# A change to a kernel

A Trainium2 kernel in Tile. Each change is traced through the code before it is run; then its result is given, and at the end why.

## The inputs

From the reference program:

~~~python
D_MODEL = 1024
BATCH = 1
SEQ = 256
DEPTH = 2
EPS = 1e-6
HEAD_DIM = 64
ATTN_PATTERNS = ((128, 1), (512, 4), (2048, 16))
N_ATTN_GROUPS = 3
HEADS_PER_GROUP = 8
N_ATTN_HEADS = N_ATTN_GROUPS * HEADS_PER_GROUP
ATTN_WIDTH = N_ATTN_HEADS * HEAD_DIM
ATTN_OUT_WIDTH = HEADS_PER_GROUP * HEAD_DIM
ROPE_THETA = 10000.0
SSD_WIDTH = 2 * D_MODEL
SSD_HEAD_DIM = 64
SSD_HEADS = SSD_WIDTH // SSD_HEAD_DIM
SSD_GROUPS = 8
SSD_HEADS_PER_GROUP = SSD_HEADS // SSD_GROUPS
SSD_STATE = 128
SSD_CHUNK = 128
SSD_CONV = 4
SSD_XBC_WIDTH = SSD_WIDTH + 2 * SSD_GROUPS * SSD_STATE
LRU_BLOCKS = 16
LRU_BLOCK_WIDTH = 80
LRU_WIDTH = LRU_BLOCKS * LRU_BLOCK_WIDTH
LRU_CONV = 4
LRU_C = 8.0
N_BRANCHES = 3
IN_SPLITS = (ATTN_WIDTH, ATTN_WIDTH, ATTN_WIDTH, SSD_WIDTH, SSD_XBC_WIDTH, SSD_HEADS,
             LRU_WIDTH, LRU_WIDTH, N_BRANCHES * D_MODEL)
IN_COLS = sum(IN_SPLITS)
MOE_GROUPS = 4
EXPERTS_PER_GROUP = 8
N_EXPERTS = MOE_GROUPS * EXPERTS_PER_GROUP
TOP_K = 2
~~~

The reference program's inputs, by name, type and shape:

~~~text
x: float32 [1, 256, 1024]
c: float32 [1, 1024]
positions: int32 [1, 256]
ada_w: float32 [2, 1024, 6144]
ada_b: float32 [2, 6144]
norm1_g: float32 [2, 1024]
norm2_g: float32 [2, 1024]
w_in: float32 [2, 1024, 16416]
ssd_conv_w: float32 [2, 4, 4096]
ssd_conv_b: float32 [2, 4096]
ssd_dt_bias: float32 [2, 32]
ssd_a_log: float32 [2, 32]
ssd_d: float32 [2, 32]
ssd_norm_g: float32 [2, 2048]
lru_conv_w: float32 [2, 4, 1280]
lru_conv_b: float32 [2, 1280]
lru_w_r: float32 [2, 16, 80, 80]
lru_b_r: float32 [2, 1280]
lru_w_i: float32 [2, 16, 80, 80]
lru_b_i: float32 [2, 1280]
lru_lambda: float32 [2, 1280]
w_br_attn: float32 [2, 512, 1024]
w_br_ssd: float32 [2, 2048, 1024]
w_br_lru: float32 [2, 1280, 1024]
w_out: float32 [2, 1024, 1024]
router_wg: float32 [2, 1024, 4]
router_bg: float32 [2, 4]
router_we: float32 [2, 1024, 4, 8]
router_be: float32 [2, 4, 8]
exp_w_gate: float32 [2, 32, 1024, 512]
exp_w_up: float32 [2, 32, 1024, 512]
exp_w_down: float32 [2, 32, 512, 1024]
final_g: float32 [1024]
~~~

## The kernel

This version passes the check below. Parts that the changes do not touch are left out, as marked.

~~~python
import math
from collections import deque
from contextlib import ExitStack, nullcontext
import numpy as np
import concourse.bass as bass
import concourse.tile as tile
from concourse import mybir
F32 = mybir.dt.float32
F32R = mybir.dt.float32r
I32 = mybir.dt.int32
AF = mybir.ActivationFunctionType
OP = mybir.AluOpType
AX = mybir.AxisListType
DEPTH = 2
EPS = 1e-6
NEG = -1e30
CAP = 64
N_PAGES, N_HALF = 42, 11
DENSE, BRANCH, OUT, MOE = (4, 8), (99, 9), (99, 4), (99, 0)
IF_AT, MOE_IF, MOE_CLAIM, MOE_LAST = 8, 6, 7, 3
LEAD, OUT_LEAD = 4, 3
Q0, K0, V0, Z0, X0, DT0, LG0, LX0, MG0 = 0, 1536, 3072, 4608, 6656, 10752, 10784, 12064, 13344
def _chunks():
    ch = []
    def put(kind, i, c0, n=512):
        ch.append((kind, i, [(c0, c0 + n)]))
    b0, c0 = X0 + 2048, X0 + 3072
    for s in range(2):
        put("B", s, b0 + 512 * s)
        put("C", s, c0 + 512 * s)
        put("X", 2 * s, X0 + 1024 * s)
        put("X", 2 * s + 1, X0 + 1024 * s + 512)
        for i in (2 * s, 2 * s + 1):
            put("z", i, Z0 + 512 * i)
    for g in range(3):
        put("v", g, V0 + 512 * g)
    for hp in range(4):
        for kind, base in (("q", Q0), ("k", K0)):
            ch.append((kind, hp, [(base + (8 * g + 2 * hp + j) * 64 + 32 * e, base + (8 * g + 2 * hp + j) * 64 + 32 * e + 32)
                                  for e in range(2) for g in range(3) for j in range(2)]))
    put("lx", 0, LX0)
    put("lx", 1, LX0 + 512)
    ch.append(("lxg", 0, [(LX0 + 1024, LX0 + 1280), (LG0, LG0 + 256)]))
    put("lg", 0, LG0 + 256)
    put("lg", 1, LG0 + 768)
    for b in (1, 0, 2):
        for n in range(2):
            put("m", (n, b), MG0 + 1024 * b + 512 * n)
    return ch
CHUNKS = _chunks()
CHUNK_W = [sum(hi - lo for lo, hi in pieces) for _, _, pieces in CHUNKS]
CHUNK_AT = [1024 * sum(CHUNK_W[:i]) for i in range(len(CHUNKS) + 1)]
def _straddles(i):
    return 0 < i < 10 and (128 * i) % 80 != 0
LRU_B = [0]
for _i in range(10):
    LRU_B.append(LRU_B[-1] + (4 if _straddles(_i) else 2))
_COLS = {}
_nc = 0
# ... lines 60 to 63 left out
NCOL = _nc
MODC = _COLS["cw"][0]
_CONST = {}
def _consts():
    i = np.arange(128)
    parts = []
    def put(name, a):
        off = sum(p.shape[1] for p in parts)
        _CONST[name] = (off, off + a.shape[1])
        parts.append(np.ascontiguousarray(a, dtype=np.float32))
    le = (i[:, None] <= i[None, :]).astype(np.float32)
    put("ident", np.eye(128))
    put("le", le)
    put("ones", np.ones((128, 1)))
    put("gt", 1.0 - le)
    put("sel", i[:, None] % 32 == 0)
    put("fold", i[:, None] % 32 == np.arange(32)[None, :])
    put("freq", np.broadcast_to((np.float32(10000.0) ** (-np.arange(32, dtype=np.float32) / np.float32(32)))[None],
                                (128, 32)))
    put("slot", np.broadcast_to(np.arange(1, CAP + 1, dtype=np.float32)[None], (128, CAP)))
    put("w4", np.broadcast_to(np.arange(4, 0, -1, dtype=np.float32)[None], (128, 4)))
    put("w8", np.broadcast_to(np.arange(8, 0, -1, dtype=np.float32)[None], (128, 8)))
    masks = []
    for dil, win in ((1, 128), (4, 512), (16, 2048)):
        d = 128 + i[:, None] - np.arange(256)[None, :]
        masks.append(np.where((d >= 0) & (d <= win) & (d % dil == 0), 0.0, NEG))
    put("mask", np.concatenate(masks, axis=1))
    return np.concatenate(parts, axis=1)
CONSTS = _consts()
EARLY = _CONST["mask"][0]
def bc(ap, shape):
    return ap.to_broadcast(shape)
class Pages:
    def __init__(self, pool, n):
        self.pool, self.n, self.live, self.on_free = pool, n, 0, None
    def get(self, shape, dtype, name):
        assert self.live < self.n, name
        self.live += 1
        return self.pool.tile(shape, dtype, name=name, tag="page")
    def free(self, n=1):
        self.live -= n
        if self.on_free:
            self.on_free()
class Ring:
    def __init__(self, nc, pages, loads):
        self.nc, self.pages, self.loads = nc, pages, deque(loads)
        self.ready = deque()
        self.reserve = 0
        self.ahead = 8
        pages.on_free = self.pump
        self.on = False
    def start(self):
        self.on = True
        self.pump()
    def pump(self):
        while self.on and self.loads and len(self.ready) < self.ahead and self.pages.live < self.pages.n - self.reserve:
            self.issue()
    def issue(self):
        shape, src = self.loads.popleft()
        t = self.pages.get(shape, F32, "w")
        self.last = self.nc.sync.dma_start(t, src).ins
        self.ready.append(t)
    def take(self):
        if not self.ready:
            self.issue()
        t = self.ready.popleft()
        self.pump()
        return t
class Side:
    def __init__(self):
        self.clock, self.threads = 0, []
    def add(self, gen):
        self.threads.append([self.clock, gen])
    def tick(self, most=3):
        self.clock += 1
        n = 0
        for t in list(self.threads):
            if n >= most:
                break
            if t[0] <= self.clock:
                n += 1
                try:
                    t[0] = self.clock + next(t[1])
                except StopIteration:
                    self.threads.remove(t)
    def drain(self, keep=0):
        while len(self.threads) > keep:
            self.tick(99)
def trunk(tc, a, out):
    nc = tc.nc
    ctx = ExitStack()
    with ctx:
        cpool = ctx.enter_context(tc.tile_pool(name="const", bufs=1))
        small = ctx.enter_context(tc.tile_pool(name="small", bufs=1))
        ppool = ctx.enter_context(tc.tile_pool(name="pages", bufs=N_PAGES))
        psum = ctx.enter_context(tc.tile_pool(name="ps", bufs=1, space=bass.MemoryType.PSUM))
        Trunk(tc, nc, a, out, cpool, small, ppool, psum).run()
class Trunk:
    def __init__(self, tc, nc, a, out, cpool, small, ppool, psum):
        self.tc, self.nc, self.a, self.out = tc, nc, a, out
        self.cpool, self.small, self.psum = cpool, small, psum
        self.pages = Pages(ppool, N_PAGES)
        self.side = Side()
        self.nsplit = 0
        self.on_pool = False
        self.table_op = None
    def const(self, name):
        lo, hi = _CONST[name]
        return self.cn[:, lo:hi]
    def col(self, l, name):
        lo, hi = _COLS[name]
        if lo < MODC:
            return self.modc[:, l, lo:hi]
        assert l == self.cols_of
        return self.cols[:, lo - MODC:hi - MODC]
    def k(self, shape, name, bufs=2, dtype=F32):
        return self.small.tile(shape, dtype, name=name, tag=name, bufs=bufs)
    def half(self, shape, name, dtype=F32):
        return self.small.tile(shape, dtype, name=name, tag="half", bufs=N_HALF)
    def warm(self, f, after):
        t = self.k([128, 1], "warm", 1)
        self.act(t, after, f, scale=0.0)
    def pm(self):
        t = self.psum.tile([128, 512], F32, name="pm", tag="pm", bufs=4)
        return t
    def ps(self):
        t = self.psum.tile([128, 512], F32, name="pside", tag="pside", bufs=4)
        return t
    def after(self, ins):
        return self.tc.issue_after(ins) if ins else nullcontext()
    def mm(self, o, l, r, start=True, stop=True):
        return self.nc.tensor.matmul(o, l, r, start=start, stop=stop, skip_group_check=True)
    def mm3(self, o, lh, ll, rh, rl, start, stop):
        self.mm(o, lh, rh, start, False)
        self.mm(o, lh, rl, False, False)
        self.mm(o, ll, rh, False, stop)
    def tr(self, o, i):
        self.nc.tensor.transpose(o, i, self.ident)
    def act(self, o, i, f, chain=False, **kw):
        if not chain and f in (AF.Copy, AF.Identity, AF.Square):
            self.nc.scalar.activation(out=o, in_=i, func=f, **kw)
            return
        with self.after(self.table_op):
            self.table_op = self.nc.scalar.activation(out=o, in_=i, func=f, **kw).ins
    def copy(self, o, i):
        self.nc.scalar.activation(out=o, in_=i, func=AF.Copy)
    def tt(self, o, x, y, op):
        self.nc.vector.tensor_tensor(out=o, in0=x, in1=y, op=op)
    def ts(self, o, x, s1, op0, s2=None, op1=None):
        if op1 is None:
            self.nc.vector.tensor_scalar(o, x, s1, None, op0=op0)
        else:
            self.nc.vector.tensor_scalar(o, x, s1, s2, op0=op0, op1=op1)
    def stt(self, o, x, s, y, op0, op1):
        self.nc.vector.scalar_tensor_tensor(out=o, in0=x, scalar=s, in1=y, op0=op0, op1=op1)
    def rmax(self, o, x):
        self.nc.vector.tensor_reduce(out=o, in_=x, axis=AX.X, op=OP.max)
    def rsum(self, o, x):
        self.nc.vector.tensor_reduce(out=o, in_=x, axis=AX.X, op=OP.add)
    def split_act(self, hi, lo, src):
        self.copy(hi, src)
        self.tt(lo, src, hi.bitcast(F32), OP.subtract)
    def run(self):
        nc, a = self.nc, self.a
        self.cn = self.cpool.tile([128, CONSTS.shape[1]], F32, name="cn")
        self.modc = self.cpool.tile([128, DEPTH, MODC], F32, name="modc")
        self.x = [self.pages.get([128, 1024], F32, f"x{b}") for b in range(2)]
        cT = self.cpool.tile([128, 8], F32, name="cT")
        pos = self.cpool.tile([128, 2], I32, name="pos")
# ... lines 233 to 240 left out
        self.eps = self.cpool.tile([128, 1], F32, name="eps")
        nc.vector.memset(self.eps, EPS)
        self.ler = self.cpool.tile([128, 128], F32R, name="ler")
        self.oner = self.cpool.tile([128, 1], F32R, name="oner")
        self.gtr = self.cpool.tile([128, 128], F32R, name="gtr")
        self.acol = [self.cpool.tile([128, 32], F32, name=f"acol{l}") for l in range(DEPTH)]
        ca = self.k([128, 8], "ca", 1)
        self.act(ca, cT, AF.Silu)
        self.c32 = self.cpool.tile([128, 8, 32], F32, name="c32")
# ... lines 250 to 266 left out
    def load_cols(self, l):
        self.cols = self.k([128, NCOL - MODC], "cols", 1)
        self.rows = self.k([128, 100], "rows", 1)
        self.nc.gpsimd.dma_start(self.cols, self.a["cols"][l])
        self.nc.gpsimd.dma_start(self.rows, self.a["rows"][l])
        self.cols_of = l
    def rope_tables(self, pos):
# ... lines 274 to 276 left out
        self.cos = self.cpool.tile([128, 2, 32], F32, name="cos")
        self.sin = self.cpool.tile([128, 2, 32], F32, name="sin")
        self.nsin = self.cpool.tile([128, 2, 32], F32, name="nsin")
# ... lines 280 to 297 left out
    def ada_job(self, l, n, kind, i):
        return Job(self, "ada", [([128, 2, 512], self.a["ada_w"][l, n, q]) for q in range(4)], (l, n, kind, i))
    def gate_page(self, l, i):
        g = self.gate[l, i] = self.pages.get([128, 1024], F32, "gate")
        src = self.a["ada_b"][l:l + 1, (2 + 3 * i) * 1024:(3 + 3 * i) * 1024]
        self.nc.gpsimd.dma_start(g, bass.AP(tensor=src.tensor, offset=src.offset, ap=[[0, 128], [1, 1024]]))
    def spread(self, p, row, start=True):
        self.mm(p, self.const("le")[0:1], row, start, True)
    def ada_finish(self, job):
# ... lines 307 to 328 left out
    def rstd(self, o, ss, n):
        self.act(o, ss, AF.Sqrt, scale=1.0 / n, bias=self.eps)
        self.nc.vector.reciprocal(o, o)
    def square(self, b, n, ss, junk):
        self.act(junk, self.x[b][:, 512 * n:512 * n + 512], AF.Square, accum_out=ss[:, n:n + 1])
        if n == 0:
            self.ts(ss[:, 0:1], ss[:, 0:1], 1.0 / 1024, OP.mult, EPS, OP.add)
    def rms(self, ss):
        r = self.k([128, 1], "rs", 4)
        self.act(r, ss[:, 1:2], AF.Sqrt, scale=1.0 / 1024, bias=ss[:, 0:1])
        self.nc.vector.reciprocal(r, r)
        return r
    def norm(self, b, junk):
        ss = self.k([128, 2], "ss", 4)
        for n in range(2):
            self.square(b, n, ss, junk[:, 512 * n:512 * n + 512])
        return self.rms(ss)
    def dense_claim(self):
        self.hT, self.hh, self.hl = [[self.pages.get([128, 4, 256], d, n) for h in range(2)]
                                     for n, d in (("hT", F32), ("hh", F32R), ("hl", F32R))]
    def dense_norm(self, l):
        self.dg = []
        for b in range(2):
            d = self.half([128, 128], "dg")
            self.ts(d, self.ident, self.norm(b, self.hh[b].rearrange("p k t -> p (k t)")), OP.mult)
            self.dg.append(d)
    def dense_x(self, h):
        for kp in (2 * h, 2 * h + 1):
            p = self.ps().rearrange("p (k t) -> p k t", k=2)
            for k in range(2):
                kc = 2 * kp + k
                for b in range(2):
                    self.mm(p[:, k, b * 128:(b + 1) * 128], self.x[b][:, kc * 128:(kc + 1) * 128], self.dg[b])
            self.dense_xT[kp] = p
    def dense_T(self, l, h):
        for i in range(2):
            s = slice(2 * i, 2 * i + 2)
            self.modulate(l, 0, 2 * h + i, self.dense_xT[2 * h + i])
            self.split_act(self.hh[h][:, s], self.hl[h][:, s], self.hT[h][:, s])
            self.prepare_to(2 * h + i + 1 if l else i + 1)
        self.pages.free()
    def modulate(self, l, which, kp, p):
        gs = self.acol[l][:, 16 * which:16 * which + 8]
        sh = self.acol[l][:, 16 * which + 8:16 * which + 16]
        for k in range(2):
            kc = 2 * kp + k
            o = self.hT[kc // 4][:, kc % 4]
            if k:
                self.act(o, p[:, k], AF.Identity, scale=gs[:, kc:kc + 1], bias=sh[:, kc:kc + 1])
            else:
                self.ts(o, p[:, k], gs[:, kc:kc + 1], OP.mult, sh[:, kc:kc + 1], OP.add)
    def x_T(self, kp, xn):
        p = self.ps().rearrange("p (k t) -> p k t", k=2)
        for k in range(2):
            kc = 2 * kp + k
            for b in range(2):
                self.tr(p[:, k, b * 128:(b + 1) * 128], xn[b][:, kc * 128:(kc + 1) * 128])
        return p
    def router_start(self, l):
        gs, sh = self.acol[l][:, 16:24], self.acol[l][:, 24:32]
        wr = self.k([128, 8, 36], "wr", 1)
        self.nc.gpsimd.dma_start(wr, self.a["w_router"][l])
        yield 1
        p = self.ps()
        for kc in range(8):
            self.mm(p[:, 0:36], bc(sh[:, kc:kc + 1], [128, 128]), wr[:, kc], kc == 0, kc == 7)
        self.rbias = self.k([128, 36], "rbias", 1)
        self.tt(self.rbias, p[:, 0:36], self.rows[:, 64:100], OP.add)
        self.tt(wr, wr, bc(gs[:, :, None], [128, 8, 36]), OP.mult)
        self.wr = wr
    def logits(self, n):
        if n == 0:
            self.lbank = self.pm()
        for kp in (2 * n, 2 * n + 1):
            p = self.x_T(kp, self.x)
            o = self.half([128, 2, 256], "xT")
            self.copy(o[:, 0], p[:, 0])
            self.nc.vector.tensor_copy(o[:, 1], p[:, 1])
            for k in range(2):
                kc = 2 * kp + k
                for b in range(2):
                    self.mm(self.lbank[:, b * 36:b * 36 + 36], o[:, k, b * 128:(b + 1) * 128], self.wr[:, kc], kc + b == 0, kc == 7)
    def layer_jobs(self, l):
# ... lines 412 to 445 left out
        B, C, X = ([(j, q) for q in range(4)] for j in (main[0], main[1], main[2]))
# ... lines 447 to 463 left out
    def layer(self, l, phases):
# ... lines 465 to 467 left out
        if l == 0:
            self.gate = {}
            E = mybir.EngineType
# ... lines 471 to 483 left out
    def begin(self, jobs, lead=LEAD):
        self.seq, self.split_to = jobs, 0
        self.prepare_to(lead)
    def prepare_to(self, n):
        while self.split_to < min(n, len(self.seq)):
            j, q = self.seq[self.split_to]
            if q is not None:
                j.prepare(q)
            self.split_to += 1
# ... lines 493 to 519 left out
        self.act(u, u, AF.Exp, scale=-1.0)
# ... lines 521 to 530 left out
    def layer_start(self, l):
        self.xbc, self.yT, self.merged, self.rot = {}, {}, {}, {}
        self.lx, self.lg, self.vt = {}, {}, {}
        self.attn_left = 4
        self.ssd_done, self.rz = 0, None
        self.dt = None
    def dt_start(self, l, bank):
        t = self.half([128, 256], "dtT")
        self.copy(t, bank[:, 0:256])
        self.side.add(self.dt_part(l, t))
# ... lines 541 to 569 left out
    def chunk_done(self, job):
        l, kind, i = job.arg
        B = job.banks
# ... lines 573 to 622 left out
    def conv(self, o, src, w, b):
        self.act(o, src, AF.Identity, scale=w[:, 3:4], bias=b)
        for s in (1, 2, 3):
            self.stt(o[:, s:], src[:, :256 - s], w[:, 3 - s:4 - s], o[:, s:], OP.mult, OP.add)
    def rope(self, src, b):
        o = self.half([128, 6, 2, 32], "rot")
        t = self.half([128, 6, 2, 32], "rott")
        s4 = src[:, 0:384].rearrange("p (e h f) -> p e h f", e=2, h=6)
        self.tt(o.rearrange("p h e f -> p e h f"), s4, bc(self.cos[:, b][:, None, None, :], [128, 2, 6, 32]), OP.mult)
        self.tt(t[:, :, 0], s4[:, 1], bc(self.nsin[:, b][:, None, :], [128, 6, 32]), OP.mult)
        self.tt(t[:, :, 1], s4[:, 0], bc(self.sin[:, b][:, None, :], [128, 6, 32]), OP.mult)
        self.tt(o, o, t, OP.add)
        return o
    def attn_pair(self, l, hp):
        yield 1
        T = {}
        for kind in "qk":
            T[kind] = self.pages.get([128, 3, 256], F32, kind + "T")
            rot = self.rot.pop((kind, hp))
            for b in range(2):
                p = self.ps()
                for g in range(3):
                    self.tr(p[:, g * 128:(g + 1) * 128], rot[b][:, 2 * g:2 * g + 2].rearrange("p j e f -> p (j e f)"))
                self.copy(T[kind][:, :, b * 128:(b + 1) * 128], p[:, 0:384].rearrange("p (g t) -> p g t", g=3))
        q, k = T["q"], T["k"]
        yield 1
        Pa = self.pages.get([128, 2, 384], F32, "Pa")
        Pb = [self.pages.get([128, 768], F32, "Pb") for j in range(2)]
        mx = self.k([128, 2, 2], "mx", 3)
        den = self.k([128, 2, 2], "den", 3)
        sl = [slice(64 * j, 64 * j + 64) for j in range(2)]
        pb = [self.ps(), self.ps()]
# ... lines 655 to 661 left out
        for gs in ((0, 1), (2,)):
            pb = [self.ps(), self.ps()]
            n, lo = 256 * len(gs), 256 * gs[0]
            for i, g in enumerate(gs):
                for j in range(2):
                    self.mm(pb[j][:, 256 * i:256 * i + 256], q[sl[j], g, 128:256], k[sl[j], g])
            for j in range(2):
                self.stt(Pb[j][:, lo:lo + n], pb[j][:, 0:n], 0.125, self.const("mask")[:, lo:lo + n], OP.mult, OP.add)
        self.pages.free(2)
        for j in range(2):
            self.rmax(mx[:, 1, j:j + 1], Pb[j])
        self.ts(mx, mx, -1.0, OP.mult)
        yield 1
        P = [[Pa[:, j], Pb[j]] for j in range(2)]
        for j in range(2):
            for b in range(2):
                self.act(P[j][b], P[j][b], AF.Exp, bias=mx[:, b, j:j + 1], accum_out=den[:, b, j:j + 1])
        self.nc.vector.reciprocal(den, den)
        for j in range(2):
            for b in range(2):
                self.ts(P[j][b], P[j][b], den[:, b, j:j + 1], OP.mult)
        yield 3
        if 0 not in self.rot:
            self.rot[0] = (self.pages.get([128, 4, 256], F32R, "yah"), self.pages.get([128, 4, 256], F32R, "yal"))
        py = self.ps()
        for g in range(3):
            t = self.pages.get([128, 2, 384], F32, "PT")
            for j in range(2):
                p = self.ps()
                self.tr(p[:, 0:128], Pa[:, j, g * 128:(g + 1) * 128])
                for c in range(2):
                    self.tr(p[:, 128 + 128 * c:256 + 128 * c], Pb[j][:, g * 256 + c * 128:g * 256 + c * 128 + 128])
                if j:
                    self.copy(t[:, j], p[:, 0:384])
                else:
                    self.nc.vector.tensor_copy(t[:, j], p[:, 0:384])
            v = self.vt[g]
            for c, o, s in ((0, py[:, 0:256], slice(0, 256)), (1, py[:, 128:256], slice(256, 384))):
                for j in range(2):
                    h = 2 * hp + j
                    self.mm(o[64 * j:64 * j + 64], v[:, c, 64 * h:64 * h + 64], t[:, j, s], g == 0 and c == 0, g == 2 and c == 1)
            self.pages.free()
        self.pages.free(3)
        hi, lo = self.rot[0]
        self.split_act(hi[:, hp], lo[:, hp], py[:, 0:256])
        self.attn_left -= 1
        if not self.attn_left:
            self.pages.free(3)
            self.yT[0] = ([hi], [lo])
    def ssd_groups(self, l, groups):
        yield 1
        while self.dt is None:
            yield 1
        for g in groups:
            yield from self.ssd_group(l, g)
        self.pages.free(2)
    def ssd_group(self, l, g):
        Bt = self.xbc["B", g // 4][:, g % 4]
        Ct = self.xbc["C", g // 4][:, g % 4]
        X = self.xbc["X", g // 2]
# ... lines 722 to 724 left out
        R = []
# ... lines 726 to 729 left out
        L = self.pages.get([128, 2, 4, 128], F32, "L")
        D = self.pages.get([128, 1024], F32, "D")
        self.nc.vector.memset(L[:, 0, 0, 0:1], 0.0)
        self.nc.vector.memset(D[:, 0:1], 0.0)
        cb = self.half([128, 3, 128], "cb")
        self.nc.vector.memset(cb[:, 0, 0:1], 0.0)
        pcb, pxt = self.ps(), self.ps()
        self.mm(pcb[:, 0:256], Bt[:, 0:128], Ct)
# ... lines 738 to 742 left out
        self.tt(cb[:, 0::2], pc[:, 0::2], bc(self.const("le")[:, None, :], [128, 2, 128]), OP.mult)
        self.copy(cb[:, 1], pc[:, 1])
        for c in range(2):
            p = self.ps()
            for i in range(2):
                self.mm(p, self.gtr, R[c][:, i].rearrange("p h l -> p (h l)"), i == 0, i == 1)
            self.act(L[:, c], p.rearrange("p (h l) -> p h l", h=4), AF.Exp)
        self.pages.free(2)
        xd = D[:, 0:512].rearrange("p (c h d) -> p c h d", c=2, h=4)
        x0 = D[:, 512:768].rearrange("p (h d) -> p h d", h=4)
        E = D[:, 768:1024].rearrange("p (j t) -> p j t", j=2)
# ... lines 754 to 776 left out
        self.tt(xt, xt, E, OP.add)
        self.pages.free(2)
        self.ssd_done += 1
    def gate_z(self, l, i, z):
        while self.ssd_done < 2 * i + 2:
            yield 1
        y = self.xbc["X", i]
        self.act(z, z, AF.Silu)
        self.tt(y, y, z, OP.mult)
        self.act(z, y, AF.Square)
        hi = self.pages.get([128, 4, 256], F32R, "yzh")
        lo = self.pages.get([128, 4, 256], F32R, "yzl")
        for t in range(4):
            c = self.col(l, "sn")[:, 4 * i + t:4 * i + t + 1]
            self.act(hi[:, t], y[:, t], AF.Copy, scale=c)
            self.stt(lo[:, t], y[:, t], c, hi[:, t].bitcast(F32), OP.mult, OP.subtract)
        if i == 0:
            self.nc.gpsimd.tensor_tensor(out=self.zsum, in0=z[:, 0:2], in1=z[:, 2:4], op=OP.add)
        else:
            for h in range(2):
                self.nc.gpsimd.tensor_tensor(out=self.zsum, in0=self.zsum, in1=z[:, 2 * h:2 * h + 2], op=OP.add)
        self.pages.free(2)
        hs, ls = self.zT
        hs.append(hi)
        ls.append(lo)
        if i == 3:
            self.yT[1] = self.zT
            yield 5
            rz = self.k([128, 2], "rz", 2)
            p = self.ps()
            for b in range(2):
                for t in range(2):
                    self.mm(p[:, b:b + 1], self.zsum[:, t, b * 128:(b + 1) * 128], self.const("ones"), t == 0, t == 1)
            self.rstd(rz, p[:, 0:2], 2048)
            self.rz = rz
    def third(self, u, name, dtype=F32):
        return self.pages.get([128, 4, 256], dtype, name) if u < 2 else self.half([128, 2, 256], name, dtype)
    def lru_gates(self, l, part, w):
        if part == 0:
            self.lr, self.li, self.lt = [[self.third(u, n) for u in range(3)] for n in ("lr", "li", "lt")]
            self.lp = {}
        def x(i):
            return self.lx[i // 4][:, i % 4]
        def done(i):
            p = self.lp.pop(i)
            r, ig = self.lr[i // 4][:, i % 4], self.li[i // 4][:, i % 4]
            self.act(r, p[:, 0], AF.Sigmoid, bias=self.col(l, "lbr")[:, i:i + 1])
            self.act(ig, p[:, 1], AF.Sigmoid, bias=self.col(l, "lbi")[:, i:i + 1])
            self.act(self.lt[i // 4][:, i % 4], r, AF.Tanh, scale=self.k8[:, 0, i:i + 1])
            self.tt(ig, ig, x(i), OP.mult)
        for i in (2 * part, 2 * part + 1):
# ... lines 828 to 832 left out
            if off:
                for g in range(2):
                    wo = w[:, b0 + 2 * g + 1]
                    self.mm(p[0:64, g], wo[:, 0:64], x(i - 1), False, True)
                    self.mm(self.lp[i - 1][64:128, g], wo[:, 64:128], x(i), False, True)
            if i:
                done(i - 1)
        if i == 9:
            done(9)
            self.pages.free(2)
            self.side.add(self.lru(l))
    def lru(self, l):
        sizes = [4, 4, 2]
        rp, ip, tp = self.lr, self.li, self.lt
        for u in range(3):
            for t in range(sizes[u]):
                i = 4 * u + t
                self.act(rp[u][:, t], rp[u][:, t], AF.Exp, scale=self.k8[:, 1, i:i + 1])
            sq = self.pages.get([128, 4, 256], F32, "lsq")[:, 0:sizes[u]]
            self.act(sq, rp[u], AF.Square)
            self.stt(tp[u], sq, 1.0, tp[u], OP.add, OP.mult)
            self.pages.free()
            yield 2
        for u in range(3):
            self.act(tp[u], tp[u], AF.Sqrt)
        yield 1
        for u in range(3):
            self.tt(ip[u], ip[u], tp[u], OP.mult)
        yield 1
        his, los = [], []
        for u in range(3):
            for t in range(sizes[u]):
                self.nc.vector.tensor_tensor_scan(tp[u][:, t], rp[u][:, t], ip[u][:, t], 0.0, OP.mult, OP.add)
                if t % 2:
                    yield 1
            self.tt(tp[u], tp[u], self.lg[u], OP.mult)
            yield 1
            hi, lo = [self.pages.get([128, 4, 256], F32R, n)[:, 0:sizes[u]] for n in ("ylh", "yll")]
            self.copy(hi, tp[u])
            yield 1
            self.tt(lo, tp[u], hi.bitcast(F32), OP.subtract)
            his.append(hi)
            los.append(lo)
            if u < 2:
                self.pages.free(4)
            yield 1
        self.yT[2] = (his, los)
    def wait(self, b):
        while b not in self.yT:
            self.side.tick(99)
        return self.yT[b]
    def branch_done(self, job):
        l, n, b = job.arg
        B = job.banks
        while self.rz is None:
            self.side.tick(99)
        if n not in self.merged:
            self.merged[n] = self.pages.get([128, 2, 512], F32, "mg")
        mg = self.merged[n]
        for t in range(2):
            if b == 1:
                self.stt(mg[:, t], B[t], self.rz[:, t:t + 1], self.sg[:, t], OP.mult, OP.mult)
            else:
                self.tt(self.sg[:, t], B[t], self.sg[:, t], OP.mult)
                self.tt(mg[:, t], mg[:, t], self.sg[:, t], OP.add)
        self.pages.free()
        if n == 1:
            self.pages.free(2 * len(self.yT[b][0]))
        if b == 2:
            hi = self.pages.get([128, 4, 256], F32R, "mgh")
            lo = self.pages.get([128, 4, 256], F32R, "mgl")
            for u in range(2):
                p = self.ps()
                for t in range(2):
                    for bb in range(2):
                        kc = 2 * u + t
                        self.tr(p[:, t * 256 + bb * 128:t * 256 + bb * 128 + 128], mg[:, bb, kc * 128:(kc + 1) * 128])
                p3 = p.rearrange("p (t f) -> p t f", t=2)
                self.split_act(hi[:, 2 * u:2 * u + 2], lo[:, 2 * u:2 * u + 2], p3)
            self.pages.free()
            self.yT[3 + n] = ([hi], [lo])
            if n == 1:
                self.warm(AF.Sqrt, mg[:, 1, 0:1])
                self.pages.free(4)
    def out_half(self, job, n):
        g = self.gate[job.arg[0], 0]
        sl = slice(512 * n, 512 * n + 512)
        for b in range(2):
            t = self.half([128, 512], "ot")
            self.tt(t, job.banks[2 * n + b], g[:, sl], OP.mult)
            self.tt(self.x[b][:, sl], self.x[b][:, sl], t, OP.add)
        if n == 0:
            self.ss = [self.k([128, 2], "ss", 4) for b in range(2)]
        for b in range(2):
            self.square(b, n, self.ss[b], self.half([128, 512], "sq"))
        self.logits(n)
    def out_done(self, job):
        self.out_half(job, 1)
        self.pages.free(5)
    def expert_loads(self, l):
        a, out = self.a, []
        for i in range(16):
            for w, nq in (("exp_g", 4), ("exp_u", 4), ("exp_d", 4)):
                for q in range(nq):
                    for e in (2 * i, 2 * i + 1):
                        out.append(([128, 2, 512], a[w][l, e, q]))
        return out
    def route(self, l, r):
        nc = self.nc
        R = self.half([128, 8, 64], "route")
# ... lines 943 to 947 left out
        for o, lo, hi in ((gl, 0, 4), (le.rearrange("p b g e -> p b (g e)"), 4, 36)):
# ... lines 949 to 957 left out
        def first_max(o, x, mx, wts, r, n):
            t = self.k([128, r, 1], f"rfm{r}", 2)
            self.rmax(mx, x)
            yield
            self.tt(o, x, bc(mx, [128, r, n]), OP.is_equal)
            yield
            self.tt(o, o, bc(wts[:, None, :], [128, r, n]), OP.mult)
            yield
            self.rmax(t, o)
            yield
            self.tt(o, o, bc(t, [128, r, n]), OP.is_equal)
            yield
        def experts():
            yield from first_max(o1, le, m1, self.const("w8"), 8, 8)
            self.stt(lx, o1, -3e38, le, OP.mult, OP.add)
            yield
            yield from first_max(o2, lx, m2, self.const("w8"), 8, 8)
        def groups():
            yield from first_max(oh, gl, m, self.const("w4"), 2, 4)
            self.tt(eg, gl, bc(m, [128, 2, 4]), OP.subtract)
            yield
            self.act(eg, eg, AF.Exp)
            yield
            self.rsum(pg, eg)
            yield
# ... lines 983 to 988 left out
        A = self.k([128, 2, 4, 8], "rA", 1, F32R)
# ... lines 990 to 1017 left out
        def rest():
            self.stt(self.wo, self.pos, float(CAP) + 0.5, W, OP.is_gt, OP.mult)
            self.rmax(mf, p3[:, 0:32])
            nc.vector.tensor_copy(self.most, mf)
        return rest
    def moe(self, l):
        nc, ring, pages = self.nc, self.ring, self.pages
# ... lines 1025 to 1036 left out
        def gather(j):
            S = self.half([128, 2, 4, 64], "S", F32R)
# ... lines 1039 to 1055 left out
        def ways_back(j):
# ... lines 1057 to 1061 left out
            ST = self.half([128, 2, 2, 128], "ST", F32R)
# ... lines 1063 to 1090 left out
        def turn(av):
            p = self.ps()
            for k in range(4):
                self.tr(p[:, k * 128:(k + 1) * 128], av[:, k * 128:(k + 1) * 128])
            aT = self.half([128, 4, 128], "eaT")
            self.copy(aT.rearrange("p k s -> p (k s)"), p)
            return aT
        def down_part(i, aT, last=False):
            yh, yl = ye
            ws = st[i // 2][2][:, i % 2:i % 2 + 1]
            for n in range(2):
                p = self.pm()
                for q in range(2):
                    wa, wb = ring.take(), ring.take()
                    for k in range(2):
                        kc = 2 * q + k
                        for e, wt in ((0, wa), (1, wb)):
                            self.mm(p[64 * e:64 * e + 64], aT[:, kc, 64 * e:64 * e + 64], wt[:, k], kc == 0, kc == 3)
                    pages.free(2)
                sl = slice(512 * n, 512 * n + 512)
                yt = self.half([128, 512], "yt")
                self.stt(yt, p, ws, g2[:, sl], OP.mult, OP.mult)
                self.split_act(yh[:, sl], yl[:, sl], yt)
                if last:
                    combine(i, n)
        def combine(i, n):
            ST = st[i // 2][1]
            sl = slice(512 * n, 512 * n + 512)
            for b in range(2):
                p = self.ps()
                self.mm(p, ST[:, i % 2, b], ye[0][:, sl], True, False)
                self.mm(p, ST[:, i % 2, b], ye[1][:, sl], False, True)
                self.tt(self.x[b][:, sl], self.x[b][:, sl], p, OP.add)
        xe = [pages.get([128, 4, 256], F32, "xe") for h in range(2)]
# ... lines 1125 to 1129 left out
        for i in range(16):
# ... lines 1131 to 1148 left out
            elif i + 1 < 16:
                gather(i // 2 + 1)
            if i == 14 and l + 1 == DEPTH:
                self.final_gain()
            if i == 14 and l + 1 < DEPTH:
                self.dense_claim()
            if i == 14:
                ring.reserve = MOE_LAST
            if i == 2 and l + 1 < DEPTH:
                self.load_cols(l + 1)
            down_part(i, aT, i == 15)
            if i == 15 and l + 1 < DEPTH:
                self.on_pool = True
                self.begin(self.jobs[l + 1][-1], 2)
                self.on_pool = False
        pages.free(9)
    def overflow(self, l):
        nc, tc, a = self.nc, self.tc, self.a
        flag = nc.values_load(self.most[0:1, 0:1], min_val=0, max_val=256)
        with tc.If(flag > CAP):
            hT = self.hT = [self.pages.get([128, 4, 256], F32, "hT") for h in range(2)]
            ow = [self.pages.get([128, 2, 512], F32, "ow") for q in range(4)]
            for kp in range(4):
                p = self.ps().rearrange("p (k t) -> p k t", k=2)
                for k in range(2):
                    fs = slice((2 * kp + k) * 128, (2 * kp + k) * 128 + 128)
                    for b in range(2):
                        for i, part in enumerate((self.xnh, self.xnl)):
                            self.mm(p[:, k, b * 128:(b + 1) * 128], part[b][:, fs].bitcast(F32), self.ident, i == 0, i == 1)
                self.modulate(l, 1, kp, p)
            with tc.For_i(0, 32, 1) as e:
                self.table_op = None
                pw = {}
                for w in ("exp_g", "exp_u"):
                    pw[w] = [self.pm(), self.pm()]
                    for q in range(4):
                        t = ow[q]
                        nc.sync.dma_start(t, a[w][l, bass.ds(e, 1), q].rearrange("o p k n -> (o p) k n"))
                        for k in range(2):
                            kc = 2 * q + k
                            for b in range(2):
                                self.mm(pw[w][b], hT[kc // 4][:, kc % 4, b * 128:(b + 1) * 128], t[:, k], kc == 0, kc == 7)
                aT = []
                for b in range(2):
                    av = self.half([128, 512], "oa")
                    self.act(av, pw["exp_g"][b], AF.Silu)
                    self.tt(av, av, pw["exp_u"][b], OP.mult)
                    p = self.ps()
                    for k in range(4):
                        self.tr(p[:, k * 128:(k + 1) * 128], av[:, k * 128:(k + 1) * 128])
                    t = self.half([128, 4, 128], "oaT")
                    self.copy(t.rearrange("p k s -> p (k s)"), p)
                    aT.append(t)
                for n in range(2):
                    pd = [self.pm(), self.pm()]
                    for q in range(2):
                        t = ow[2 * n + q]
                        nc.sync.dma_start(t, a["exp_d"][l, bass.ds(e, 1), 2 * n + q].rearrange("o p k n -> (o p) k n"))
                        for k in range(2):
                            kc = 2 * q + k
                            for b in range(2):
                                self.mm(pd[b], aT[b][:, kc], t[:, k], kc == 0, kc == 3)
                    sl = slice(512 * n, 512 * n + 512)
                    for b in range(2):
                        t = self.half([128, 512], "oy")
                        self.tt(t, pd[b], self.gate[l, 1][:, sl], OP.mult)
                        self.stt(self.x[b][:, sl], t, self.wo[:, b, bass.ds(e, 1)], self.x[b][:, sl], OP.mult, OP.add)
            self.pages.free(6)
    def final_gain(self):
        fg = self.fg = self.pages.get([128, 1024], F32, "fg")
        self.nc.gpsimd.dma_start(fg[0:1], self.a["final_g"])
        for n in range(2):
            p, sl = self.ps(), slice(512 * n, 512 * n + 512)
            self.spread(p, fg[0:1, sl])
            self.copy(fg[:, sl], p)
    def final(self):
        nc, fg = self.nc, self.fg
        for b in range(2):
            o = self.pages.get([128, 1024], F32, "o")
            r = self.norm(b, o)
            for n in range(2):
                sl = slice(512 * n, 512 * n + 512)
                self.stt(o[:, sl], self.x[b][:, sl], r, fg[:, sl], OP.mult, OP.mult)
                nc.sync.dma_start(self.out[b * 128:(b + 1) * 128, sl], o[:, sl])
class Job:
    def __init__(self, T, kind, loads, arg, width=512):
        self.T, self.kind, self.loads, self.arg, self.width = T, kind, loads, arg, width
        self.hl = {}
    def prepare(self, q):
        T = self.T
        w = T.ring.take()
        if self.kind in ("ada", "lru", "dt"):
            self.hl[q] = w
            return
        shape = self.loads[q][0]
        hi = T.pages.get(shape, F32R, "wh")
        lo = T.pages.get(shape, F32R, "wl")
        T.copy(hi, w)
        T.nsplit += 1
        eng = T.nc.gpsimd if T.nsplit % 2 == 0 or T.on_pool else T.nc.vector
        eng.tensor_tensor(out=lo, in0=w, in1=hi.bitcast(F32), op=OP.subtract)
        T.pages.free()
        self.hl[q] = (hi, lo)
    def product(self, q):
        T, nq = self.T, len(self.loads)
        if self.kind == "lru":
            T.lru_gates(self.arg[0], q, self.hl.pop(q))
            T.pages.free()
            return
        if self.kind == "ada":
            if q == 0:
                self.banks = [T.ps() if self.arg[0] == T.l == 0 and self.arg[2] == "c" and self.arg[3] < 16 else T.pm()]
            p, w = self.banks[0], self.hl[q]
            for k in range(2):
                kc = 2 * q + k
                r, j = divmod(kc, 4)
                T.mm(p[32 * j:32 * j + 32], T.c32[:, kc], w[:, k], r == 0, r == 1)
            T.pages.free()
            return
        if self.kind == "dt":
            p, w = T.ps(), self.hl.pop(q)
            for kc in range(8):
                r, j = divmod(kc, 4)
                for i, h in enumerate((T.hh, T.hl)):
                    T.mm(p[32 * j:32 * j + 32, 0:256], w[:, kc], h[kc // 4][:, kc % 4].bitcast(F32), r + i == 0, r + i == 2)
            T.pages.free()
            T.dt_start(self.arg[0], p)
            return
        hi, lo = self.hl.pop(q)
        if self.kind == "feat":
            if q == 0:
                self.banks = [T.ps(), T.ps()] if self.arg == (0, "X", 0) else [T.pm(), T.pm()]
            for t in range(4):
                o = self.banks[t // 2][:, (t % 2) * 256:(t % 2) * 256 + 256]
                for k in range(2):
                    kc = 2 * q + k
                    hh, hl = T.hh[kc // 4][:, kc % 4], T.hl[kc // 4][:, kc % 4]
                    ts = slice(t * 128, t * 128 + 128)
                    T.mm3(o, hi[:, k, ts], lo[:, k, ts], hh, hl, kc == 0 and t % 2 == 0, kc == 7)
        elif self.kind == "out":
            if q == 0:
                self.banks = []
            if q in (0, 2):
                self.banks += [T.pm() if q == 0 else T.ps() for _ in range(2)]
            h, n, k0 = q // 4, (q // 2) % 2, q % 2
            yh, yl = T.wait(3 + h)
# ... lines 1295 to 1300 left out
            if q == 6:
                T.out_half(self, 0)
        else:
            if q == 0:
                self.banks = [T.pm(), T.pm()]
            for b in range(2):
                bs = slice(b * 128, b * 128 + 128)
                for k in range(2):
                    kc = 2 * q + k
                    if self.kind == "tok":
                        yh, yl = T.hh, T.hl
                    else:
                        yh, yl = T.wait(self.arg[2])
                    T.mm3(self.banks[b][:, 0:self.width], yh[kc // 4][:, kc % 4, bs], yl[kc // 4][:, kc % 4, bs], hi[:, k], lo[:, k],
                          kc == 0, kc == 2 * nq - 1)
        T.pages.free(2)
    def finish(self):
        T = self.T
        if self.kind in ("lru", "dt"):
            return
        {"ada": T.ada_finish, "tok": T.chunk_done, "feat": T.chunk_done, "branch": T.branch_done,
         "out": T.out_done}[self.kind](self)
def _tiles(w, rows, n):
    lead = w.shape[:-2]
    k = len(lead)
    w = w.reshape(lead + (rows // 256, 2, 128, n, 512))
    return np.ascontiguousarray(w.transpose(tuple(range(k)) + (k + 3, k, k + 2, k + 1, k + 4)))
def lay_out(inp):
    L = DEPTH
    f = {k: np.asarray(v) for k, v in inp.items()}
    def cols(v):
        return v.reshape(L, -1, 128).transpose(0, 2, 1)
# ... lines 1333 to 1352 left out
        at, before = slice(128 * i, 128 * i + 128), slice(128 * i - 128, 128 * i)
# ... lines 1354 to 1381 left out
def kernel(**inputs):
# ... lines 1383 to 1386 left out
    for name, arr in lay_out(inputs).items():
        arrays[f"in_{name}_dram"] = arr
        args[name] = nc.dram_tensor(f"in_{name}_dram", arr.shape, mybir.dt.from_np(arr.dtype), kind="ExternalInput").ap()
    out = nc.dram_tensor("out_0_dram", (256, 1024), F32, kind="ExternalOutput").ap()
# ... lines 1391 to 1395 left out
~~~

## The check

Each version is built for the chip and then run in the instruction-level simulator with its race detector on. The run must end, and the outputs must be finite and agree with the reference within bounds. A version can fail by a data race, a semaphore race, a deadlock, NaN or inf, wrong values, a read of memory that it has not written, or a refusal by the build. The simulator fills memory that was never written with NaN and refuses most reads of bytes that still belong to an earlier tile. Tile gives a tile its slot at its first write; tiles of one tag take their slots in the order in which the code first writes them, while other ready work may be reordered; a deadlock over slots is found when the kernel is built.

## Change 1, to the kernel above

~~~diff
--- before.py
+++ after.py
@@ -15,7 +15,7 @@
 EPS = 1e-6
 NEG = -1e30
 CAP = 64
-N_PAGES, N_HALF = 42, 11
+N_PAGES, N_HALF = 42, 10
 DENSE, BRANCH, OUT, MOE = (4, 8), (99, 9), (99, 4), (99, 0)
 IF_AT, MOE_IF, MOE_CLAIM, MOE_LAST = 8, 6, 7, 3
 LEAD, OUT_LEAD = 4, 3
@@ -38,12 +38,14 @@
         for kind, base in (("q", Q0), ("k", K0)):
             ch.append((kind, hp, [(base + (8 * g + 2 * hp + j) * 64 + 32 * e, base + (8 * g + 2 * hp + j) * 64 + 32 * e + 32)
                                   for e in range(2) for g in range(3) for j in range(2)]))
+    for n in range(2):
+        put("m", (n, 1), MG0 + 1024 + 512 * n)
     put("lx", 0, LX0)
     put("lx", 1, LX0 + 512)
     ch.append(("lxg", 0, [(LX0 + 1024, LX0 + 1280), (LG0, LG0 + 256)]))
     put("lg", 0, LG0 + 256)
     put("lg", 1, LG0 + 768)
-    for b in (1, 0, 2):
+    for b in (0, 2):
         for n in range(2):
             put("m", (n, b), MG0 + 1024 * b + 512 * n)
     return ch
@@ -164,8 +166,6 @@
         self.cpool, self.small, self.psum = cpool, small, psum
         self.pages = Pages(ppool, N_PAGES)
         self.side = Side()
-        self.nsplit = 0
-        self.on_pool = False
         self.table_op = None
     def const(self, name):
         lo, hi = _CONST[name]
@@ -679,7 +679,7 @@
         self.nc.vector.reciprocal(den, den)
         for j in range(2):
             for b in range(2):
-                self.ts(P[j][b], P[j][b], den[:, b, j:j + 1], OP.mult)
+                self.act(P[j][b], P[j][b], AF.Copy, scale=den[:, b, j:j + 1])
         yield 3
         if 0 not in self.rot:
             self.rot[0] = (self.pages.get([128, 4, 256], F32R, "yah"), self.pages.get([128, 4, 256], F32R, "yal"))
@@ -691,10 +691,7 @@
                 self.tr(p[:, 0:128], Pa[:, j, g * 128:(g + 1) * 128])
                 for c in range(2):
                     self.tr(p[:, 128 + 128 * c:256 + 128 * c], Pb[j][:, g * 256 + c * 128:g * 256 + c * 128 + 128])
-                if j:
-                    self.copy(t[:, j], p[:, 0:384])
-                else:
-                    self.nc.vector.tensor_copy(t[:, j], p[:, 0:384])
+                self.copy(t[:, j], p[:, 0:384])
             v = self.vt[g]
             for c, o, s in ((0, py[:, 0:256], slice(0, 256)), (1, py[:, 128:256], slice(256, 384))):
                 for j in range(2):
@@ -791,10 +788,10 @@
             self.act(hi[:, t], y[:, t], AF.Copy, scale=c)
             self.stt(lo[:, t], y[:, t], c, hi[:, t].bitcast(F32), OP.mult, OP.subtract)
         if i == 0:
-            self.nc.gpsimd.tensor_tensor(out=self.zsum, in0=z[:, 0:2], in1=z[:, 2:4], op=OP.add)
+            self.tt(self.zsum, z[:, 0:2], z[:, 2:4], OP.add)
         else:
             for h in range(2):
-                self.nc.gpsimd.tensor_tensor(out=self.zsum, in0=self.zsum, in1=z[:, 2 * h:2 * h + 2], op=OP.add)
+                self.tt(self.zsum, self.zsum, z[:, 2 * h:2 * h + 2], OP.add)
         self.pages.free(2)
         hs, ls = self.zT
         hs.append(hi)
@@ -848,11 +845,12 @@
             for t in range(sizes[u]):
                 i = 4 * u + t
                 self.act(rp[u][:, t], rp[u][:, t], AF.Exp, scale=self.k8[:, 1, i:i + 1])
-            sq = self.pages.get([128, 4, 256], F32, "lsq")[:, 0:sizes[u]]
+            sq = self.third(u, "lsq")
             self.act(sq, rp[u], AF.Square)
             self.stt(tp[u], sq, 1.0, tp[u], OP.add, OP.mult)
-            self.pages.free()
-            yield 2
+            if u < 2:
+                self.pages.free()
+            yield 1
         for u in range(3):
             self.act(tp[u], tp[u], AF.Sqrt)
         yield 1
@@ -863,11 +861,9 @@
         for u in range(3):
             for t in range(sizes[u]):
                 self.nc.vector.tensor_tensor_scan(tp[u][:, t], rp[u][:, t], ip[u][:, t], 0.0, OP.mult, OP.add)
-                if t % 2:
-                    yield 1
             self.tt(tp[u], tp[u], self.lg[u], OP.mult)
             yield 1
-            hi, lo = [self.pages.get([128, 4, 256], F32R, n)[:, 0:sizes[u]] for n in ("ylh", "yll")]
+            hi, lo = self.third(u, "ylh", F32R), self.third(u, "yll", F32R)
             self.copy(hi, tp[u])
             yield 1
             self.tt(lo, tp[u], hi.bitcast(F32), OP.subtract)
@@ -875,7 +871,6 @@
             los.append(lo)
             if u < 2:
                 self.pages.free(4)
-            yield 1
         self.yT[2] = (his, los)
     def wait(self, b):
         while b not in self.yT:
@@ -897,7 +892,7 @@
                 self.tt(mg[:, t], mg[:, t], self.sg[:, t], OP.add)
         self.pages.free()
         if n == 1:
-            self.pages.free(2 * len(self.yT[b][0]))
+            self.pages.free(2 * min(len(self.yT[b][0]), 2 if b == 2 else 4))
         if b == 2:
             hi = self.pages.get([128, 4, 256], F32R, "mgh")
             lo = self.pages.get([128, 4, 256], F32R, "mgl")
@@ -1158,9 +1153,7 @@
                 self.load_cols(l + 1)
             down_part(i, aT, i == 15)
             if i == 15 and l + 1 < DEPTH:
-                self.on_pool = True
                 self.begin(self.jobs[l + 1][-1], 2)
-                self.on_pool = False
         pages.free(9)
     def overflow(self, l):
         nc, tc, a = self.nc, self.tc, self.a
@@ -1244,9 +1237,7 @@
         hi = T.pages.get(shape, F32R, "wh")
         lo = T.pages.get(shape, F32R, "wl")
         T.copy(hi, w)
-        T.nsplit += 1
-        eng = T.nc.gpsimd if T.nsplit % 2 == 0 or T.on_pool else T.nc.vector
-        eng.tensor_tensor(out=lo, in0=w, in1=hi.bitcast(F32), op=OP.subtract)
+        T.tt(lo, w, hi.bitcast(F32), OP.subtract)
         T.pages.free()
         self.hl[q] = (hi, lo)
     def product(self, q):
~~~

### Trace

1. The hunks in order.
- `N_HALF` 11 → 10: one slot less in tag "half".
- `_chunks`: the two `("m", (n, 1))` chunks move in front of `lx`; `CHUNK_AT` and the job order follow.
- `__init__`, `moe`, `Job.prepare`: `nsplit` and `on_pool` go; the `lo` subtraction always runs on VectorE, writing an F32R page.
- `attn_pair`: normalisation of `P[j][b]` moves from `ts` to `act(... AF.Copy, scale=den[...])`; the PSUM evacuation to `t[:, j]` is always ScalarE.
- `gate_z`: the `zsum` adds move from GpSimd to VectorE.
- `lru`: `sq`, `hi`, `lo` come from `third`, so u = 2 uses tag "half"; one `free` becomes conditional; several yields go.
- `branch_done`: the page count freed at n == 1 is capped.

2. Engine moves. In `prepare`, the line `T.tt(lo, w, hi.bitcast(F32), OP.subtract)` has all operands in SBUF from partition 0. It has the same form as `split_act`, and `hi` is written by `T.copy(hi, w)` just before. The `zsum` adds have SBUF inputs starting at partition 0, so no quadrant mismatch arises. At i == 0 `zsum` is written before it is read. `self.copy(t[:, j], p[:, 0:384])` reads PSUM from ScalarE, which is legal; each j has its own `ps()` tile, and Tile places the waits on the transposes. No manual semaphore is removed anywhere. No printed line still uses `nsplit` or `on_pool`.

3. Is `act(P, P, AF.Copy, scale=den[:, b, j:j+1])` legal? `gate_z` issues `self.act(hi[:, t], y[:, t], AF.Copy, scale=c)` with a [128,1] fp32 pointer, and the Trainium skill (ScalarE: Activation LUTs) states that scale may be a per-partition pointer operand. `den` is written by `accum_out`, then inverted by `reciprocal(den, den)`; the read-after-write across engines is a tracked tile dependency. `act` sends Copy past the table chain. The values equal those of the `ts`.

4. Page counts in `lru`. First loop: u = 0, 1 each get a page and free one; u = 2 gets a half and frees nothing, which balances. Last loop: before the change 6 pages were taken, now 4 pages and 2 halves. In `branch_done` at n == 1: for b = 2, `len` is 3 and 2·min(3,2) = 4, matching the 4 pages. For b = 1, `len` is 4 and 2·min(4,4) = 8; for b = 0, `len` is 1 and the count is 2; both unchanged. Shapes for u = 2: `half([128,2,256])` equals the old slice `[:, 0:2]`, 2048 bytes, the size of the existing `[128,512]` halves. The slot size stays and SBUF shrinks by 2 KiB, so space is no issue.

5. Does the chunk order still suit `merged`? `branch_done` writes `mg` fresh only for b == 1 and adds for the rest. The order is still 1, 0, 2 for each n, so the first write precedes the adds. `merged[0]` and `merged[1]` now live as 2 pages through the whole LRU phase, and the 8 pages of `yT[1]` are freed before it, so page pressure in that phase drops by 6. How `layer_jobs` attaches the branch job to an "m" chunk is left out. The printed `main[0], main[1], main[2]` index only the first three chunks, which did not move. `branch_done` ticks until `rz` is set and `wait(1)` ticks until `yT[1]` exists, so the earlier position cannot read them unset.

6. Half slots in the LRU phase, 10 available. `lru_gates` part 0 makes `lr[2]`, `li[2]`, `lt[2]`: 3 halves, first written in `done(8)`. Whether `lx[2]` and `lg[2]` are halves is decided in `chunk_done`, left out. The printed `if u < 2: self.pages.free(4)` frees nothing for u = 2, and `free(2)` at i == 9 covers only `lx[0]`, `lx[1]`, which fits halves for the third parts: at most 5 so far. Added: `lsq` at u = 2, written by Square and read by the next `stt`, so released at once. Then `ylh`, `yll` at u = 2. At the write of `ylh`, `lr[2]` and `li[2]` have had their last reads in the scans and `lg[2]` in the `tt`; only `lt[2]` is still needed. The LRU thread itself peaks at about 5 to 6.

7. Can other halves stack on top? `rope` takes "rot" and "rott" per b. "rott" dies within `rope`; "rot" lives until the transposes of `attn_pair`. One pair holds 4 rot tiles, and the `yield 1` before the transposes lets the next q chunk add up to 2 rot and 2 rott: 8 at worst by the printed lines. In the old order `lx` followed k3 directly, so rot of pair 3 could meet the LRU halves. Now two "m" chunks and two branch jobs stand between, which separates them further. That separation fits the cut from 11 to 10. `cb`, `dtT` belong to the SSD phase, whose schedule is left out.

8. How long do `ylh[2]`, `yll[2]` live? Their readers are the `mm3` of the branch jobs with b = 2: kc = 8, 9 give `yh[2][:, 0]` and `yh[2][:, 1]`, inside the 2-wide tile. The last reader is the n = 1 branch. After it `out_half` takes per n: 2 "ot", 2 "sq", 2 "xT", each read right after its write. The two long-lived halves are gone or about to go, and their readers are issued earlier in code, so no later half can block them. No cycle is visible.

9. MoE phase with 10 slots. Printed halves: `route` R, `S`, `ST`, `eaT`, `yt`, and in `overflow` "oa" ×2, "oaT" ×2, "oy" ×4 in turn. `ST` lives over two trips of i, `S` until its `ways_back`. Inside the loop the two "oaT" stay until the last `pd` matmul, the rest die at once: about 4 live plus whatever is held across the `If`. What is held there sits in `moe`, `gather`, `route`, left out. This phase gets no relief from the change other than the smaller pool.

10. Fewer yields in `lru`. The thread issues more work per tick; data order inside it is unchanged. `self.lg[u]` is read at tick offsets 1+1+1+1+1 after the start instead of 2+2+2+1+1 plus scan yields. Does `lg[u]` exist by then? Side threads start at part 4 of the "lru" job, whose place relative to the `lg` chunks is in `layer_jobs`, left out. A missing key would stop the build; no printed line shows it.

11. Weighing. Page accounting balances, operands are legal, every new tile is written before its read, and the branch order keeps b == 1 first. No printed line leads to a fault. The open risks lie in unseen code: a slot deadlock on tag "half" at 10, then the earlier read of `self.lg[u]`. The riskiest new access is the pair `ylh`/`yll` at u = 2 in the smaller pool; it is closed by `self.pages.free(2 * min(len(self.yT[b][0]), 2 if b == 2 else 4))` for the count and by the early release of the other LRU halves. The forecast is a pass.

Verdict before the run: it passes the check (chance of passing: 66 in 100).

### Result

The version deadlocked.

~~~text
DeadlockException: Deadlock detected!
Tile oa_7881 (needed by I-7774, BassTileConditionalBlock from kernel.py::1161) is waiting for a slot of tag 'half' of pool 'small' (bufs=10); only 3 of that tag's slots are held (by ST_7536, S_7671, route_6337), but this control-flow block can't start until as many are free as its body uses.
If the tiles on a line above must be live at the same time, raise bufs= for their tag or give some of them another tag.
  line 1382, in kernel: with tile.TileContext(nc) as tc:
~~~

## Trying a fix

The message concerns tag 'half' of pool 'small': bufs=10, with 3 slots held by ST_7536, S_7671 and route_6337, so 7 are free. The waiting block, I-7774, is the conditional in `overflow`, and it cannot start until as many slots are free as its body uses. That body names 8 halves: for each b one "oa" and one "oaT", which is 4, and for each n and b one "oy", which is 4 more. The message fits a count of all 8; step 9 counted about 4 live at once. With 11 slots, 11 - 3 = 8 sufficed exactly; `N_PAGES, N_HALF = 42, 10` leaves one too few. A repair has to supply one more slot or need one fewer. Restoring 11 also keeps the margin elsewhere for the new u = 2 halves from `third`, whereas merging tiles in `overflow` would not.

~~~diff
--- before.py
+++ after.py
@@ -16,5 +16,5 @@
 NEG = -1e30
 CAP = 64
-N_PAGES, N_HALF = 42, 10
+N_PAGES, N_HALF = 42, 11
 DENSE, BRANCH, OUT, MOE = (4, 8), (99, 9), (99, 4), (99, 0)
 IF_AT, MOE_IF, MOE_CLAIM, MOE_LAST = 8, 6, 7, 3
~~~

With 11 slots and the same 3 holders, 8 are free, which equals the 8 halves of the `overflow` body, so the block can start. The slot size is that of the passing version, so the extra 2 KiB per partition should fit. The remaining risk is a fault behind this one: `lsq`, `ylh` and `yll` at u = 2 in the second layer, or a later failure at run time from the moved chunks. The count makes a pass likely. Chance of passing: 88 in 100.

The patched version passed the check.

The pass confirms that the slot shortage is gone and that no second fault stood behind it in the check; the patched version was not run on a chip. The patch cures the fault for the check by giving up one part of the change, the slot saved on tag "half" (2 KiB per partition). Every other hunk stays, tested only together. Merging halves in `overflow` was not tried.

## Why change 1 failed

The rule comes from the message: as it puts it, this control-flow block can't start until as many slots of the tag are free as its body uses. That this is 8 for "half" is inferred: 7 free slots were too few, one more slot passed, and the body makes 8 such tiles, so they add up even where their lives do not overlap. The sum cannot be required beyond `bufs`: the same body makes 8 "pm" tiles, that tag has 4 slots, and the kernel passes. If the same three tiles were held before the change, the eleventh slot left `overflow` no margin. The last readers of the held tiles cannot be fixed from the printed lines.

On a chip. The build stops while the instructions are being ordered, so no program exists and nothing reaches a chip.

The trace in hindsight. Step 9 visited the right place and used the wrong count. It listed the halves of `overflow` and then concluded "about 4 live plus whatever is held across the `If`". It assumed without checking that a `tc.If` needs only as many slots as its body has tiles live at once, as in straight code. The sum of its own list leaves room for only 2 held tiles at `N_HALF` 10, and it had named `route`, `S` and `ST` as halves of that phase. The call of `overflow` is left out, so the exact number held could not be confirmed, but the thin margin was visible.

Step 7's "That separation fits the cut from 11 to 10" assumed that the rope and LRU phases set the constant. Step 11 named a slot deadlock on tag "half" at 10 as its first open risk, but placed it in unseen code and said "No printed line leads to a fault"; that is false, since `N_HALF` and the half tiles of `overflow` are printed. Step 8's "each read right after its write" is false of the "sq" tiles, which only receive the output of Square and are never read; this did not decide the result. Step 11 ranked `ylh`/`yll` the riskiest new access. Those tiles and the earlier read of `self.lg[u]` both stand in the patched version, which passed.

To carry over. When `bufs` of a tag is lowered, count every tile of that tag made inside each `tc.If` body, up to the tag's `bufs`, not only its peak of live tiles, and add the tiles held when the block has to start. If that sum equals the old constant, and the body makes fewer such tiles than the old `bufs`, the cut has no room.
